# A change to a kernel

A Trainium2 kernel in raw Bass. Each change is traced through the code before it is run; then its result is given, and at the end why.

## The inputs

From the reference program:

~~~python
D_MODEL = 1024
BATCH = 1
SEQ = 512
DEPTH = 1
D_FF = 2816
RMS_EPS = 1e-6
N_DIR = 2
D_HYENA = 512
HYENA_ORDER = 2
HYENA_BANDS = 16
HYENA_EMB = 2 * HYENA_BANDS + 1
HYENA_FFN = 64
HYENA_MIN_DECAY = abs(math.log(1e-2)) / 1.5
HYENA_MAX_DECAY = abs(math.log(1e-2)) / 0.3
FILTER_EPS = 1e-6
D_RWKV = 512
RWKV_HEAD = 64
RWKV_HEADS = D_RWKV // RWKV_HEAD
DECAY_LORA = 64
AAA_LORA = 64
GATE_LORA = 160
GN_EPS = 64e-5
N_HY_IN = 3 * D_HYENA
N_RW_IN = 3 * D_RWKV + N_DIR * (DECAY_LORA + AAA_LORA) + GATE_LORA
N_GATE = 2 * D_MODEL
N_IN = N_HY_IN + N_RW_IN + N_GATE
DEPTH_2 = 2
N_A = DEPTH_2 // 2
N_B = DEPTH_2 - N_A
A_HEADS = 8
A_QK_DIM = D_MODEL // 2 // A_HEADS
A_V_DIM = D_MODEL // A_HEADS
A_QK_W = A_HEADS * A_QK_DIM
A_V_W = A_HEADS * A_V_DIM
A_IN_WIDTH = 2 * A_QK_W + A_V_W + 2 * A_HEADS + A_V_W
A_CHUNK = 128
B_HEADS = 8
B_Q_LORA = 384
B_KV_LORA = 256
B_NOPE = 128
B_ROPE = 64
B_V = 128
B_QBLOCK = 128
ROPE_THETA = 10000.0
D_FF_2 = 4 * D_MODEL
EPS = 1e-6
def setup_inputs(seed=0):
    out = dict(first_inputs(seed))
    for name, value in second_inputs(seed + 1).items():
        if name != "x":
            out[name + "_2"] = value
    return out
def setup_inputs(seed=0):
    import zlib
    import numpy as np
    out = dict(_drawn_inputs(seed))
    spreads = {}
    factors = {'rw_w2': 3.657,
     'rw_k_k': 5.124,
     'rw_k_a': 3.487,
     'rw_ln_w': 4.85,
     'rw_ln_b': 8.0,
     'ffn2_norm': 3.066,
     'norm_g_2': 3.071,
     'a_head_g_2': 8.0,
     'kv_ada_b_2': 3.66,
     'kv_norm_g_2': 8.0,
     'kv_latent_g_2': 8.0,
     'b_q_latent_g_2': 8.0}
    for name, (base, spread) in spreads.items():
        noise = np.random.default_rng([zlib.crc32(name.encode()), seed]).standard_normal(out[name].shape)
        drawn = base * np.exp(spread * noise) if base else spread * noise
        out[name] = __import__('jax').numpy.asarray(drawn.astype(out[name].dtype))
    for name, factor in factors.items():
        out[name] = (out[name] * factor).astype(out[name].dtype)
    return out
~~~

## The kernel

This version passes the check below. Parts that the changes do not touch are left out, as marked.

~~~python
import math
from contextlib import ExitStack
import numpy as np
import concourse.bass as bass
from concourse import mybir
F32 = mybir.dt.float32
F32R = mybir.dt.float32r
ACT = mybir.ActivationFunctionType
ALU = mybir.AluOpType
AX = mybir.AxisListType
P = 128
D = 1024
# ... lines 13 to 28 left out
LEVELS = 6
# ... lines 30 to 32 left out
A_HEADS = 8
A_QK = 64
# ... lines 35 to 69 left out
        self.sem, self.n = sem, 0
# ... lines 71 to 92 left out
        sem = stack.enter_context(nc.semaphore(name))
# ... lines 94 to 96 left out
def opened(nc, stack, tag, n=MOST_SEMAPHORES):
    Semaphores.room(nc, n)
    sb = lambda name, shape: stack.enter_context(nc.sbuf_tensor(f"{tag}_{name}", shape, F32))
    pb = lambda name, shape: stack.enter_context(nc.psum_tensor(f"{tag}_{name}", shape, F32))
    sem = lambda name: Semaphores.take(nc, stack, f"{tag}_{name}")
# ... lines 102 to 112 left out
        sb, pb, sem = opened(nc, s, "init")
# ... lines 114 to 176 left out
def norm_programs(nc, e, sb, pb, sem, src, n, hi, lo, gain, shift=None, scale=None, root=None,
# ... lines 178 to 236 left out
    def dve_parts(eng):
# ... lines 238 to 243 left out
        elif scale is not None:
# ... lines 245 to 266 left out
def cut_programs(nc, e, sb, pb, sem, src, n, hi, lo, scratch=None):
# ... lines 268 to 300 left out
        self.shift, self.scale, self.gate, self.onto = shift, scale, gate, onto
# ... lines 302 to 317 left out
def lay_out(steps, ahead=0):
# ... lines 319 to 323 left out
    for place, st in enumerate(steps):
        if isinstance(st, Gemm):
# ... lines 326 to 328 left out
            elif tokens:
# ... lines 330 to 335 left out
            for gi, js in enumerate(st.groups):
                banks = list(range(TT)) if tokens else [2 * (groups % 2) + t for t in range(len(js))]
                groups = 0 if tokens else groups + 1
                for i in range(n_cuts):
                    it = Item()
                    it.n, it.gemm, it.gi, it.js, it.banks, it.pair = len(items), st, gi, js, banks, pair
                    it.wide, it.use, it.tap = L if tokens else len(js) * P, [], []
# ... lines 343 to 392 left out
def ring_place(raw, it):
    return raw[:, it.n % 2, 0:(it.k1 - it.k0) * it.wide].rearrange("p (k n) -> p k n", n=it.wide)
def weights_of(it):
    st, ks = it.gemm, slice(it.k0, it.k1)
    at = it.gi * L if st.kind == "tokens" else it.js[0] * P
    return st.w.rearrange("(k p) n -> p k n", p=P)[:, ks, at:at + it.wide]
# ... lines 399 to 415 left out
def dense(nc, e, tag, steps, buf, guest=None, ahead=None):
    items = ahead.items if ahead else lay_out(steps)
    begun = ahead.n if ahead else 0
    gemms = [st for st in steps if isinstance(st, Gemm)]
    with ExitStack() as s:
        sb, pb, sem = opened(nc, s, tag, 40)
# ... lines 422 to 442 left out
        def slot(t, it):
            return t[:, it.n % 2, 0:(it.k1 - it.k0) * it.wide].rearrange("p (k n) -> p k n", n=it.wide)
        def following(it):
# ... lines 446 to 462 left out
        def wait_source(eng, st, k):
            if st.fed is not None:
# ... lines 465 to 467 left out
                elif st.fed.kind == "copy":
# ... lines 469 to 471 left out
            elif isinstance(st, Norm) and st.grown is not None:
# ... lines 473 to 477 left out
        def _(sp):
            if beside:
                beside.sync(sp, -1)
            for it in items[begun:]:
# ... lines 482 to 495 left out
        def _(pe):
# ... lines 497 to 503 left out
            def products(it):
# ... lines 505 to 524 left out
                elif it.fresh:
# ... lines 526 to 573 left out
            def spread_root(st):
# ... lines 575 to 577 left out
                for g in range(TT):
                    row = e.ident[:, 32 * g:32 * g + 1].to_broadcast([P, P])
# ... lines 580 to 596 left out
            for st in steps:
# ... lines 598 to 616 left out
                elif isinstance(st, Norm) and not st.known:
# ... lines 618 to 631 left out
        def _(act):
# ... lines 633 to 647 left out
            def take_out(it):
# ... lines 649 to 660 left out
                elif st.kind == "swiglu":
# ... lines 662 to 665 left out
                elif st.kind == "sqrelu":
# ... lines 667 to 671 left out
                elif st.kind == "tokens":
# ... lines 673 to 684 left out
                elif st.feeds is not None:
# ... lines 686 to 707 left out
            for st in steps:
                if isinstance(st, Gemm):
                    for it in st.items:
                        if it.last:
                            take_out(it)
                        if following(it) and not late(it):
                            upper(following(it))
# ... lines 715 to 724 left out
                elif started == 0 and not isinstance(st, Norm):
# ... lines 726 to 737 left out
                elif st.at_boundary and following(st.at_boundary):
                    upper(following(st.at_boundary))
        @block.vector
        def _(dve):
# ... lines 742 to 757 left out
            def take_out(it):
# ... lines 759 to 762 left out
                elif st.kind == "sqrelu":
                    for t, j in enumerate(it.js):
                        both_parts(it, t, it.banks[t], j, 0.0, ALU.max)
                elif st.kind == "add":
# ... lines 767 to 771 left out
                elif st.kind == "gate":
# ... lines 773 to 776 left out
                elif st.kind == "merge":
# ... lines 778 to 783 left out
                elif st.taps:
# ... lines 785 to 825 left out
            def factors(st):
# ... lines 827 to 829 left out
                elif st.gate is not None:
# ... lines 831 to 863 left out
            for st in steps:
                if isinstance(st, Gemm):
                    for i, it in enumerate(st.items):
                        if it.last:
                            take_out(it)
                        if following(it) and not late(it):
                            lower(following(it))
# ... lines 871 to 894 left out
                elif st.at_boundary and following(st.at_boundary):
                    lower(following(st.at_boundary))
# ... lines 897 to 899 left out
        def _(pool):
# ... lines 901 to 913 left out
            for st in steps:
# ... lines 915 to 924 left out
                elif st.kind == "onto":
# ... lines 926 to 954 left out
        sb, pb, sem = opened(nc, s, tag)
# ... lines 956 to 964 left out
def shape_tables():
    f32 = np.float32
    t = {"c_ident": np.eye(P, dtype=f32)}
# ... lines 968 to 1011 left out
def hyena_filter_mlp(nc, e, I, h2, filt, tables, norm, last):
    def programs(sb, pb, sem, links):
# ... lines 1014 to 1052 left out
        def dve(eng, at):
# ... lines 1054 to 1065 left out
            for part in (PI_A, PI_B, PI_C):
                then(eng, nc.vector.scalar_tensor_tensor(y[:, :], n[:, :], -part, y[:, :], ALU.mult, ALU.add))
# ... lines 1068 to 1080 left out
def hyena_spectra(nc, e, h2, filt, cos, sin, back_tables, spec, rcol):
    N = 2 * TT
    with ExitStack() as s:
        sb, pb, sem = opened(nc, s, "hys")
# ... lines 1085 to 1107 left out
        def _(pe):
# ... lines 1109 to 1121 left out
            def spectrum(o, j):
                m = o * 4 + j
                part, f = j // 2, j % 2
# ... lines 1125 to 1128 left out
                for t in range(TT):
                    last = nc.tensor.matmul(pk[:, m % 2, t // 2, :], (cos, sin)[part][:, t, f * P:(f + 1) * P],
                                            ab[o][part][:, t, :], start=t % 2 == 0, stop=t % 2 == 1)
# ... lines 1132 to 1183 left out
        def _(dve):
# ... lines 1185 to 1201 left out
            def take_out(o, j):
                m = o * 4 + j
                part, f = j // 2, j % 2
                dve.wait_ge(even_out, m + 1)
                dve.wait_ge(k_done, 2 * m + 2)
                ev, odd = even[:, m % 2, :], pk[:, m % 2, 1, :]
                nc.vector.scalar_tensor_tensor(spec[:, o, part, f, :], odd, 1.0 / L, ev, ALU.mult, ALU.add)\
                    .then_inc(k_out, 1)
                nc.vector.scalar_tensor_tensor(spec[:, o, part, 2 + f, :], odd, -1.0 / L, ev, ALU.mult, ALU.add)\
# ... lines 1211 to 1241 left out
def hyena_long_convs(nc, e, uc, z2, cos, sin, cosT, sinT, spec, rcol, ahead):
# ... lines 1243 to 1249 left out
    with ExitStack() as s:
        sb, pb, sem = opened(nc, s, "hyl")
# ... lines 1252 to 1272 left out
        def _(pe):
# ... lines 1274 to 1286 left out
            def forward(u, f):
                half = UNITS[u][1]
                pe.wait_ge(zt_ready, 2 * u + 2)
                for odd in range(2):
                    if u > 0:
                        if odd == 0:
# ... lines 1293 to 1295 left out
                    for part, table in enumerate((cos, sin)):
                        for i in range(M):
                            t = M * odd + i
                            last = nc.tensor.matmul(pf[:, f, odd, part * HALF:(part + 1) * HALF],
# ... lines 1300 to 1302 left out
            def backward(u, f):
                half = UNITS[u][1]
                for c in range(CT):
                    if f == 0 and u > 0:
                        pe.wait_ge(o_out, CT * (u - 1) + c + 1)
                    for odd in range(2):
                        pe.wait_ge(back_ready, 2 * (M * u + f) + odd + 1)
                        to = slice(odd * L // 2, (odd + 1) * L // 2)
                        for part, table in enumerate((cosT, sinT)):
                            last = nc.tensor.matmul(po[:, c, to], back[:, half, odd, part, f, c * P:(c + 1) * P],
                                                    table[:, f, to], start=f + odd + part == 0,
                                                    stop=f == M - 1 and odd == 1 and part == 1)
# ... lines 1315 to 1356 left out
        def _(dve):
            def chain(u, f):
# ... lines 1359 to 1364 left out
                odd = pf[:, f, 1, :].rearrange("p (a n) -> p a n", a=2)
                nc.vector.tensor_tensor(zf[:, 0, :, :], ev[:, f, :, :], odd, ALU.add).then_inc(zf_ready, 1)
                nc.vector.tensor_tensor(zf[:, 1, :, :], ev[:, f, :, :], odd, ALU.subtract).then_inc(zf_ready, 1)
# ... lines 1368 to 1446 left out
        last = nc.vector.tensor_copy(pick[:, c, 2 * c:2 * c + 2], e.heads[:, 0:P:CH])
# ... lines 1448 to 1450 left out
def rwkv_features(nc, e, I, rkv, lora, lw, a, g, kk, bonus, grown, tables):
# ... lines 1452 to 1455 left out
    with ExitStack() as s:
        sb, pb, sem = opened(nc, s, "rwf")
# ... lines 1458 to 1470 left out
        picked, spread_in, inv_ready, wide, kk_ready = sem("picked"), sem("spread_in"), sem("inv"), sem("wide"), sem("kk")
# ... lines 1472 to 1486 left out
        def _(pe):
# ... lines 1488 to 1493 left out
            for n, (kind, d, c) in enumerate(jobs):
                if n == 4:
# ... lines 1496 to 1499 left out
                    for i in range(RT):
                        nc.tensor.matmul(pn[:, i, :], spread[:, 2 * i:2 * i + 2, :], nrm[:, :], start=True, stop=True)\
                            .then_inc(wide, 1)
# ... lines 1503 to 1546 left out
        def _(dve):
# ... lines 1548 to 1560 left out
            for c in range(RT):
                dve.wait_ge(wide, c + 1)
# ... lines 1563 to 1566 left out
                then(nc.vector.scalar_tensor_tensor(kd[:, :].rearrange("p (q i) -> p q i", i=QL), a[:, 0, :, c, :], -2.0,
                                                    a[:, 1, :, c, :], ALU.add, ALU.add))
                then(nc.vector.scalar_tensor_tensor(kd[:, :], kd[:, :], col(e, "rw_k_a", c), krr[:, c, :],
                                                    ALU.mult, ALU.mult))
                if c >= 2:
                    dve.wait_ge(b_done, c - 1)
                nc.vector.scalar_tensor_tensor(rk[:, c % 2, :], krr[:, c, :], 2.0, kd[:, :], ALU.mult, ALU.add)\
                    .then_inc(rk_ready, 1)
                dve.wait_ge(rk_ready, c + 1)
            for c in range(RT):
                dve.wait_ge(b_done, c + 1)
                nc.vector.tensor_tensor(bonus[:, c, :], pn[:, c, :], v[:, c, :], ALU.mult).then_inc(b_out, 1)
QL = 128
QUARTERS = L // QL
QCH = QL // CH
BEATS = [(kind, k) for k in range(LEVELS - 1) for kind in ("both", 0, 1)]
def level_columns(t, k, odd):
    b = 2**k
    return t.rearrange("p m (g two b) -> p (m g) two b", two=2, b=b)[:, :, odd, :]
def rwkv_scan(nc, e, I, rkv, lw, a, kk, y, g, bonus, rest, reset, scan_mask, levels):
    r, k, v = rkv[:, 0:RT, :], rkv[:, RT:2 * RT, :], rkv[:, 2 * RT:3 * RT, :]
    units = [(0, n) for n in range(QUARTERS)] + [(1, n) for n in reversed(range(QUARTERS))]
    U, K = len(units), LEVELS - 1
    hs = [slice(0, CH), slice(CH, P)]
    with ExitStack() as s:
        sb, pb, sem = opened(nc, s, "rws", 45)
        inc, kd, kka = sb("inc", [P, RT * QL]), sb("kd", [P, RT, QL]), sb("kka", [P, RT, QL])
        ar = [sb(f"ar{i}", [P, RT, QCH, P]) for i in range(3)]
        pend = [sb(f"pend{i}", [P, RT, QCH]) for i in range(3)]
        kb = [sb(f"kb{i}", [P, RT, QCH, P]) for i in range(2)]
        gt = [sb(f"gt{i}", [P, RT, 2, QCH, P]) for i in range(2)]
        kbt, vu = ([sb(f"{n}{i}", [P, RT, QCH, P]) for i in range(2)] for n in ("kbt", "vu"))
        xt, ta, x = ([sb(f"{n}{i}", [P, RT * QCH, CH]) for i in range(2)] for n in ("xt", "ta", "x"))
        wm = sb("wm", [P, RT * QCH, CH])
        bv = [sb(f"bv{i}", [P, QCH, RT, CH]) for i in range(2)]
        state, rhs, grown = sb("state", [P, 2, RT, CH]), sb("rhs", [P, RT, CH]), sb("grown", [P, RT, CH])
        bank = [pb(f"bank{i}", [P, RT * QCH, CH]) for i in range(4)]
        pc = [pb(f"pc{i}", [P, L]) for i in range(2)]
        pm = [pb(f"pm{i}", [P, L]) for i in range(2)]
        biased = sem("biased")
        logs_done, exps_done, kd_done, scaled, steps = (sem("logs_done"), sem("exps_done"), sem("kd_done"),
                                                        sem("scaled"), sem("steps"))
        a_done, ta_out, at_out, begun, started = sem("a_done"), sem("ta_out"), sem("at_out"), sem("begun"), sem("started")
# ... lines 1610 to 1616 stand in the diff
        block = s.enter_context(nc.Block())
        of_unit = lambda t, u: t[:, :, units[u][1] * QL:(units[u][1] + 1) * QL]
        chunks = lambda t: t.rearrange("p c (n i) -> p c n i", n=QCH)
        inc3 = inc[:, :].rearrange("p (c i) -> p c i", c=RT)
        level = lambda up, k: levels[:, up * LEVELS + k, :].unsqueeze(1)
        group = lambda t, q: t[:, 4 * q:4 * q + 4, :]
        def bank_of(q, n):
            return bank[2 * q + n % 2][:, 0:4, :]
        def chunk_of(u, n):
            d = units[u][0]
            return 2 * u + n, (n if d == 0 else QCH - 1 - n)
        def zeros_before(g):
            return 1 + (g >= U)
        @block.gpsimd
        def _(pool):
            for u in range(U):
                d, n = units[u]
                au = a[:, d, n, :, :]
                if u > 0:
                    pool.wait_ge(scaled, u)
                for c in range(RT):
                    ins = nc.gpsimd.tensor_scalar(kd[:, c, :], au[:, c, :], col(e, "rw_k_a", c), col_at(rest, c),
                                                  ALU.mult, ALU.add)
                ins.then_inc(kd_done, 1)
                pool.wait_ge(kd_done, 3 * u + 1)
                nc.gpsimd.tensor_tensor(kd[:, :, :], kd[:, :, :], of_unit(k, u), ALU.mult).then_inc(kd_done, 1)
                nc.gpsimd.tensor_tensor(kka[:, :, :], of_unit(kk, u), au, ALU.mult).then_inc(kd_done, 1)
            for c in range(RT):
                pool.wait_ge(biased, c + 1)
                nc.gpsimd.tensor_tensor(bonus[:, c, :], bonus[:, c, :], g[:, c, :], ALU.mult)
        @block.tensor
        def _(pe):
            def chain(u, phase):
                n, ph = phase // 4, phase % 4
                g, ch = chunk_of(u, n)
                aru, gtu, kbu, vuu, xtu = ar[u % 3], gt[u % 2], kbt[u % 2], vu[u % 2], xt[u % 2]
                if ph == 0:
                    pe.wait_ge(state_ready, g + zeros_before(g))
                    for c in range(RT):
                        for hd in range(2):
                            last = nc.tensor.matmul(pc[0][hs[hd], c * CH:(c + 1) * CH], aru[hs[hd], c, ch, 0:CH],
                                                    state[hs[hd], g % 2, c, :], start=True, stop=True)
                    last.then_inc(r_done, 1)
                elif ph == 1:
# ... lines 1661 to 1663 left out
                    for c in range(RT):
                        for hd in range(2):
                            last = nc.tensor.matmul(pc[1][hs[hd], c * CH:(c + 1) * CH], xtu[hs[hd], c * QCH + ch, :],
                                                    rhs[hs[hd], c, :], start=True, stop=True)
                    last.then_inc(u_done, 1)
                elif ph == 2:
                    pe.wait_ge(u_top, g + 1)
                    pe.wait_ge(u_low, g + 1)
                    for c in range(RT):
                        for hd in range(2):
                            last = nc.tensor.matmul(pc[0][hs[hd], c * CH:(c + 1) * CH], kbu[:, c, ch, hs[hd]],
                                                    vuu[:, c, ch, hs[hd]], start=True, stop=True)
                    last.then_inc(grow_done, 1)
                else:
                    for c in range(RT):
                        for hd in range(2):
                            nc.tensor.matmul(pc[1][hs[hd], c * CH:(c + 1) * CH], vuu[:, c, ch, hs[hd]],
                                             gtu[:, c, hd, ch, CH:2 * CH], start=c == 0, stop=False)
                    for c in range(RT):
                        for hd in range(2):
                            last = nc.tensor.matmul(pc[1][hs[hd], c * CH:(c + 1) * CH], state[hs[hd], g % 2, c, :],
                                                    aru[hs[hd], c, ch, CH:2 * CH], start=False, stop=c == RT - 1)
                    last.then_inc(y_done, 1)
            def begin(u):
                pe.wait_ge(scaled, u + 1)
                if u > 0:
                    pe.wait_ge(v_out, 2 * u)
                for c in range(RT):
                    for ch in range(QCH):
                        for hd in range(2):
                            m = (c * QCH + ch) * CH
                            last = nc.tensor.matmul(pm[1][hs[hd], m:m + CH], kb[u % 2][hs[hd], c, ch, CH:P],
                                                    ar[u % 3][hs[hd], c, ch, 0:CH], start=True, stop=True)
                last.then_inc(a_done, 1)
                if u > 0:
                    pe.wait_ge(b_out, u)
                for c in range(RT):
                    for ch in range(QCH):
                        for hd in range(2):
                            m = (c * QCH + ch) * CH
                            last = nc.tensor.matmul(pm[0][hs[hd], m:m + CH], ar[u % 3][hs[hd], c, ch, 0:CH],
                                                    kb[u % 2][hs[hd], c, ch, CH:P], start=True, stop=True)
                last.then_inc(a_done, 1)
            def products(u, q):
                if q == 0:
                    pe.wait_ge(ta_out, u + 1)
                    pe.wait_ge(at_out, u + 1)
                else:
                    pe.wait_ge(k_out, 2 * u + 2)
                for i in range(4):
                    c, ch = 2 * q + i // QCH, i % QCH
                    for hd in range(2):
                        last = nc.tensor.matmul(pm[hd][:, i * P:(i + 1) * P], kb[u % 2][hs[hd], c, ch, :],
                                                ar[u % 3][hs[hd], c, ch, :], start=True, stop=True)
                        if i == 3:
                            last.then_inc(g_done, 1)
            def turned(u):
                for j in range(2):
                    pe.wait_ge(masked, 4 * u + j + 1)
                    for i in range(4):
                        last = nc.tensor.transpose(pm[j][:, i * P:(i + 1) * P], kb[u % 2][:, 2 * j + i // QCH, i % QCH, :],
                                                   e.ident[:, :])
                    last.then_inc(k_done, 1)
            def values(u):
                for j in range(2):
                    pe.wait_ge(masked, 4 * u + 3 + j)
                    for i in range(4):
                        at_v = units[u][1] * QL + (i % QCH) * CH
                        last = nc.tensor.transpose(pm[j][0:CH, i * P:(i + 1) * P],
                                                   v[:, 2 * j + i // QCH, at_v:at_v + CH], e.ident[:, :])
                    last.then_inc(v_done, 1)
            def added(u):
                pe.wait_ge(v_out, 2 * u + 2)
                for ch in range(QCH):
                    for c in range(RT):
                        for hd in range(2):
                            at_b = (ch * RT + c) * CH
                            last = nc.tensor.matmul(pm[0][hs[hd], at_b:at_b + CH], gt[u % 2][0:CH, c, hd, ch, 0:CH],
                                                    vu[u % 2][0:CH, c, ch, hs[hd]], start=True, stop=True)
                last.then_inc(b_done, 1)
            def right(u, kl, q):
                i = (u * K + kl) * 2 + q
                if kl == 0:
                    pe.wait_ge(started, u + 1)
                    if u > 0:
                        pe.wait_ge(t_out, i - 1)
                else:
                    pe.wait_ge(t_out, i - 1)
                for m in range(4):
                    for hd in range(2):
                        last = nc.tensor.matmul(bank_of(q, kl + 1)[hs[hd], m, :], group(ta[u % 2], q)[hs[hd], m, :],
                                                group(xt[u % 2], q)[hs[hd], m, :], start=True, stop=True)
                last.then_inc(w_done, 1)
            def left(u, kl, q):
                i = (u * K + kl) * 2 + q
# ... lines 1759 to 1775 stand in the diff
            keep_clock(nc, e, pc[0], 6)
            for u in range(U):
                for b, (kind, kl) in enumerate(BEATS):
                    if u > 0 and b < 8:
                        chain(u - 1, b)
                    if b == 4:
                        products(u, 0)
                    elif b == 6:
                        turned(u)
                    elif b == 8:
                        products(u, 1)
                    elif b == 9:
# ... lines 1788 to 1794 stand in the diff
                        right(u, kl, 1)
                    else:
                        left(u, kl, kind)
            for phase in range(8):
                chain(U - 1, phase)
        @block.scalar
        def _(act):
            def exps(u):
                act.wait_ge(logs_done, u + 1)
                if u >= 2:
                    act.wait_ge(g_done, 4 * (u - 1))
                    act.wait_ge(k_done, 2 * (u - 1))
                nc.scalar.activation(kb[u % 2][:, :, :, CH:P], chunks(inc3), ACT.Exp, scale=-LOG_DECAY_MAX)\
                    .then_inc(exps_done, 1)
                arx = ar[u % 3][:, :, :, 0:CH]
                nc.scalar.activation(arx, arx, ACT.Exp, scale=LOG_DECAY_MAX).then_inc(exps_done, 1)
                act.wait_ge(exps_done, 3 * u + 1)
                nc.scalar.activation(inc[:, :], inc[:, :], ACT.Exp, scale=LOG_DECAY_MAX).then_inc(exps_done, 1)
            def begun_out(u):
                act.wait_ge(a_done, 2 * u + 2)
                if u >= 2:
                    act.wait_ge(w_done, 2 * K * (u - 1))
                nc.scalar.activation(ta[u % 2][:, :, :], pm[0][:, :], ACT.Copy).then_inc(ta_out, 1)
            def turned_out(u):
                if u >= 2:
                    act.wait_ge(y_done, 2 * (u - 1))
                for j in range(2):
                    act.wait_ge(k_done, 2 * u + j + 1)
                    nc.scalar.activation(kbt[u % 2][:, 2 * j:2 * j + 2, :, :], pm[j][:, :], ACT.Copy).then_inc(k_out, 1)
            def values_out(u):
                for j in range(2):
                    act.wait_ge(v_done, 2 * u + j + 1)
                    nc.scalar.activation(vu[u % 2][0:CH, 2 * j:2 * j + 2, :, :], pm[j][0:CH, :], ACT.Copy)\
                        .then_inc(v_out, 1)
            def added_out(u):
                act.wait_ge(b_done, u + 1)
                if u >= 2:
                    act.wait_ge(r_out, 2 * (u - 1))
                nc.scalar.activation(bv[u % 2][:, :, :, :], pm[0][:, :], ACT.Copy).then_inc(b_out, 1)
            def solved(u, n):
                g, ch = chunk_of(u, n)
                act.wait_ge(u_done, g + 1)
                nc.scalar.activation(vu[u % 2][CH:P, :, ch, 0:CH], pc[1][0:CH, 0:RT * CH], ACT.Copy).then_inc(u_top, 1)
            exps(0)
            begun_out(0)
            for u in range(U):
                if u > 0:
                    solved(u - 1, 0)
                if u + 1 < U:
# ... lines 1844 to 1849 left out
                if u + 1 < U:
# ... lines 1851 to 1854 left out
            solved(U - 1, 0)
            solved(U - 1, 1)
        @block.vector
        def _(dve):
# ... lines 1859 to 1861 left out
            def logs(u, part):
                d, n = units[u]
                decay = lw[:, d, n, :, :]
                exc = ar[u % 3][:, :, :, 0:CH]
                if part == 0:
                    if u >= 3:
                        dve.wait_ge(y_done, 2 * (u - 2))
                    then(nc.vector.tensor_tensor_scan(inc[:, :], reset[:, :], decay.rearrange("p c i -> p (c i)"), 0.0,
                                                      ALU.mult, ALU.add))
                elif d == 0:
                    nc.vector.tensor_tensor(exc, chunks(inc3), chunks(decay), ALU.subtract).then_inc(logs_done, 1)
                else:
                    whole = chunks(inc3)[:, :, :, CH - 1:CH].to_broadcast([P, RT, QCH, CH])
                    then(nc.vector.tensor_tensor(exc, whole, chunks(inc3), ALU.subtract))
                    nc.vector.tensor_tensor(chunks(inc3), exc, chunks(decay), ALU.add).then_inc(logs_done, 1)
            def scale(u, part):
                aru, kbu = ar[u % 3], kb[u % 2]
                inv = kbu[:, :, :, CH:P]
                if part == 0:
                    dve.wait_ge(exps_done, 3 * u + 2)
                    nc.vector.scalar_tensor_tensor(aru[:, :, :, 0:CH], chunks(of_unit(kk, u)), -1.0,
                                                   aru[:, :, :, 0:CH], ALU.mult, ALU.mult)
                elif part == 1:
                    dve.wait_ge(exps_done, 3 * u + 3)
                    nc.vector.tensor_tensor(aru[:, :, :, CH:P], chunks(of_unit(r, u)), chunks(inc3), ALU.mult)
                elif part == 2:
                    dve.wait_ge(kd_done, 3 * u + 3)
                    if u >= 2:
                        dve.wait_ge(g_done, 4 * (u - 1))
                        dve.wait_ge(k_done, 2 * (u - 1))
                    nc.vector.tensor_tensor(kbu[:, :, :, 0:CH], chunks(kd[:, :, :]), inv, ALU.mult)
                    at_end = CH - 1 if units[u][0] == 0 else 0
                    nc.vector.tensor_copy(pend[u % 3][:, :, :].unsqueeze(3), chunks(inc3)[:, :, :, at_end:at_end + 1])
                else:
                    nc.vector.tensor_tensor(inv, chunks(kka[:, :, :]), inv, ALU.mult).then_inc(scaled, 1)
            def begin(u, part):
                d = units[u][0]
                wide = [P, RT * QCH, CH]
                eye = levels[:, 2 * LEVELS, :].unsqueeze(1).to_broadcast(wide)
                if part == 0:
                    dve.wait_ge(a_done, 2 * u + 1)
                    if u >= 2:
# ... lines 1904 to 1917 stand in the diff
                    dve.wait_ge(y_done, 2 * (u - 1))
                for hd in range(2):
                    dve.wait_ge(g_done, 4 * u + 2 * q + hd + 1)
                    mask = scan_mask[:, d, :].unsqueeze(1).unsqueeze(1).to_broadcast([P, 2, QCH, P])
                    nc.vector.tensor_tensor(gt[u % 2][:, 2 * q:2 * q + 2, hd, :, :],
                                            pm[hd][:, :].rearrange("p (c n i) -> p c n i", c=2, n=QCH), mask,
                                            ALU.mult).then_inc(masked, 1)
# ... lines 1925 to 1933 stand in the diff
                    .then_inc(w_out, 1)
            def update(u, kl, q):
                i = (u * K + kl) * 2 + q
                odd = 1 - units[u][0]
                xtq = level_columns(group(xt[u % 2], q), kl + 1, odd)
                dve.wait_ge(t_done, i + 1)
                if kl == 0:
                    dve.wait_ge(started, u + 1)
                else:
# ... lines 1943 to 1952 stand in the diff
                d, quarter = units[u]
                of4 = lambda t: t[:, 0:RT * CH].rearrange("p (c i) -> p c i", c=RT)
                if ph == 0:
                    dve.wait_ge(r_done, g + 1)
                    dve.wait_ge(b_out, u + 1)
                    if g > 0:
                        dve.wait_ge(u_done, g)
                    nc.vector.tensor_tensor(rhs[:, :, :], bv[u % 2][:, ch, :, :], of4(pc[0]), ALU.add).then_inc(r_out, 1)
                elif ph == 1:
                    dve.wait_ge(u_done, g + 1)
                    nc.vector.tensor_copy(vu[u % 2][CH:P, :, ch, CH:P], of4(pc[1])[CH:P, :, :]).then_inc(u_low, 1)
                elif ph == 2:
                    dve.wait_ge(grow_done, g + 1)
                    dve.wait_ge(state_ready, g + zeros_before(g))
                    nc.vector.tensor_tensor(grown[:, :, :], state[:, g % 2, :, :], of4(pc[0]), ALU.add)\
                        .then_inc(grown_ready, 1)
                    dve.wait_ge(grown_ready, g + 1)
                    if g > 0:
                        dve.wait_ge(y_done, g)
                    decay = pend[u % 3][:, :, ch:ch + 1].to_broadcast([P, RT, CH])
                    nc.vector.tensor_tensor(state[:, (g + 1) % 2, :, :], grown[:, :, :], decay, ALU.mult)\
                        .then_inc(state_ready, 1)
                else:
                    dve.wait_ge(y_done, g + 1)
                    t0 = quarter * QL + ch * CH
                    ys = y[:, :, t0:t0 + CH]
                    if d == 0:
                        nc.vector.tensor_copy(ys, of4(pc[1])).then_inc(y_out, 1)
                    else:
                        nc.vector.tensor_tensor(ys, ys, of4(pc[1]), ALU.add).then_inc(y_out, 1)
                    if g == U - 1:
                        dve.wait_ge(state_ready, g + 2)
                        nc.vector.memset(state[:, 0, :, :], 0.0).then_inc(state_ready, 1)
            nc.vector.memset(state[:, 0, :, :], 0.0).then_inc(state_ready, 1)
            logs(0, 0)
# ... lines 1988 to 1995 stand in the diff
                    if u > 0 and b < 8:
                        chain(u - 1, b)
                    if kind == "both":
                        middle(u, kl, 0)
                        middle(u, kl, 1)
                    else:
                        update(u, kl, kind)
                    if b < 2 and following:
                        logs(u + 1, b)
                    elif b == 4:
# ... lines 2006 to 2017 stand in the diff
    with ExitStack() as s:
        sb, pb, sem = opened(nc, s, "rwn")
        cen, sq, rs = sb("cen", [P, RT, L]), sb("sq", [P, RT, L]), sb("rs", [2 * RT, L])
        pick, spread = sb("pick", [P, RT, 2 * RT]), sb("spread", [2 * RT, 2 * RT, CH])
        ps, pv, wide = pb("ps", [P, 2, L]), pb("pv", [P, L]), pb("wide", [P, RT, L])
        m_done, cen_ready, sq_ready, v_done = sem("m_done"), sem("cen"), sem("sq"), sem("v_done")
        inv_ready, rs_ready, steps, arrived = sem("inv"), sem("rs_ready"), sem("steps"), sem("arrived")
        picked, spread_in, widened, weighted = sem("picked"), sem("spread_in"), sem("widened"), sem("weighted")
        block = s.enter_context(nc.Block())
        @block.sync
        def _(sp):
            load_spread(sp, I, spread).then_inc(spread_in, 16)
            ahead.load(sp, arrived)
            ahead.arrive(sp, arrived)
        @block.tensor
        def _(pe):
            for c in range(RT):
                if c >= 2:
                    pe.wait_ge(cen_ready, c - 1)
                nc.tensor.matmul(ps[:, c % 2, :], e.heads[:, :], y[:, c, :], start=True, stop=True).then_inc(m_done, 1)
            pe.wait_ge(picked, 2)
            for c in range(RT):
                pe.wait_ge(sq_ready, c + 1)
                last = nc.tensor.matmul(pv[0:2 * RT, :], pick[:, c, :], sq[:, c, :], start=c == 0, stop=c == RT - 1)
            last.then_inc(v_done, 1)
            keep_clock(nc, e, wide[:, RT - 1, :], 8)
            pe.wait_ge(spread_in, 16)
            pe.wait_ge(rs_ready, 1)
            for c in range(RT):
                nc.tensor.matmul(wide[:, c, :], spread[:, 2 * c:2 * c + 2, :], rs[:, :], start=True, stop=True)\
                    .then_inc(widened, 1)
        @block.scalar
        def _(act):
            for c in range(RT):
                act.wait_ge(cen_ready, c + 1)
                nc.scalar.activation(sq[:, c, :], cen[:, c, :], ACT.Square).then_inc(sq_ready, 1)
            act.wait_ge(inv_ready, 1)
            nc.scalar.activation(rs[:, :], rs[:, :], ACT.Sqrt).then_inc(rs_ready, 1)
        @block.vector
        def _(dve):
            st = Steps(steps)
            def then(ins):
# ... lines 2060 to 2076 left out
            for c in range(RT):
                dve.wait_ge(widened, c + 1)
                dve.wait_ge(weighted, c + 1)
                then(nc.vector.tensor_tensor(cen[:, c, :], cen[:, c, :], wide[:, c, :], ALU.mult))
# ... lines 2081 to 2097 left out
        sb, pb, sem = opened(nc, s, "columns")
# ... lines 2099 to 2110 left out
def mlstm_gates(nc, e, I, h, rows, ccol, cosr, sinr, beside, behind):
    H = A_HEADS
    def programs(sb, pb, sem, links):
# ... lines 2114 to 2127 left out
        def sync(sp, at):
# ... lines 2129 to 2131 left out
            begin = 2 * H * A_QK + A_HEADS * P
            for g in range(2):
                sp.dma_start(raw[:, :, 32 * g:32 * g + 32], I["a_w_in_2"][0, :, begin + g * H:begin + g * H + 32]
# ... lines 2135 to 2180 left out
        def dve(eng, at):
# ... lines 2182 to 2187 left out
            if at == first + 1:
# ... lines 2189 to 2193 left out
                for part in (PI_A, PI_B, PI_C):
                    then(eng, nc.vector.scalar_tensor_tensor(ang[:, :], n[:, :], -part, ang[:, :], ALU.mult, ALU.add))
# ... lines 2196 to 2209 left out
MH_GROUPS = ((0, 1, 2), (3, 4), (5, 6, 7))
MH_ROOTS = {(4, 0): 0, (6, 0): 1}
MH_TURNS = {(4, 2): 0, (5, 0): 1, (5, 2): 2, (6, 2): 3, (7, 0): 4}
def mlstm_heads(nc, e, I, qk, v, rows, ccol, out, og, ahead):
    H, W = A_HEADS, P + 1
    group_of = {h: g for g, hs in enumerate(MH_GROUPS) for h in hs}
    left = [h for h in range(H) if h not in MH_TURNS.values()]
    with ExitStack() as s:
        sb, pb, sem = opened(nc, s, "mh", 34)
# ... lines 2219 to 2242 left out
        def _(pe):
# ... lines 2244 to 2247 left out
            def scores(n):
                h, j = units[n]
                hs = slice(64 * (h % 2), 64 * (h % 2) + 64)
                if n >= 2:
                    pe.wait_ge(p_ready, n - 1)
                nc.tensor.matmul(pS[:, n % 2, j * P:L], qk[hs, H // 2 + h // 2, j * P:(j + 1) * P],
                                 qk[hs, h // 2, j * P:L], start=True, stop=True).then_inc(s_done, 1)
# ... lines 2255 to 2290 left out
        def _(act):
# ... lines 2292 to 2307 left out
            def root(g):
                hs = MH_GROUPS[g]
                act.wait_ge(inv_ready, g + 1)
                part = rs[:, hs[0]:hs[-1] + 1, :]
                nc.scalar.activation(part, part, ACT.Sqrt).then_inc(rs_ready, 1)
# ... lines 2313 to 2331 left out
        def _(dve):
# ... lines 2333 to 2335 left out
            def columns(h):
# ... lines 2337 to 2344 left out
                hs = MH_GROUPS[g]
                if h == hs[-1]:
                    part = rs[:, hs[0]:h + 1, :]
                    nc.vector.reciprocal(part, part).then_inc(inv_ready, 1)
            def scale(k):
                dve.wait_ge(rs_ready, group_of[k] + 1)
                d = outT[:, k, :, 0:P]
                nc.vector.tensor_tensor(d, d, rs[:, k, :].unsqueeze(2).to_broadcast([P, TT, P]), ALU.mult)\
                    .then_inc(scaled, 1)
# ... lines 2354 to 2409 left out
        last = nc.tensor.matmul(ps, wl(k), xh(k), start=False, stop=k == kt - 1)
# ... lines 2411 to 2414 left out
        sb, pb, sem = opened(nc, s, "ka", 34)
# ... lines 2416 to 2483 left out
def mla_keys_queries(nc, e, I, cp, split_kv, kv_norm, qp, q_norm, cosr, sinr, kn, v, qn, qr):
    H, KT = B_HEADS, Q_LORA // P
    KV, ROPES = H + 2 * TT, 4
    N = KV + ROPES + H
    (kh, kl), (vh, vl) = split_kv
    with ExitStack() as s:
        sb, pb, sem = opened(nc, s, "kq", 44)
# ... lines 2491 to 2509 left out
        def _(pe):
# ... lines 2511 to 2523 left out
            for n in range(H):
                bank_free(n)
                three_passes(nc, ps[:, n % 4, :], lambda k: kh[:, k, n, :], lambda k: kl[:, k, n, :], c(0), c(1), 2)\
# ... lines 2527 to 2549 left out
        def _(act):
# ... lines 2551 to 2557 left out
            for n in range(H):
# ... lines 2559 to 2563 left out
                elif n < 2 * KT:
# ... lines 2565 to 2602 left out
def mla_attention(nc, e, I, qn, qr, kn, kr, v, out, ahead):
    H = B_HEADS
    scale = (NOPE + ROPE) ** -0.5
    with ExitStack() as s:
        sb, pb, sem = opened(nc, s, "at")
# ... lines 2608 to 2717 left out
def mla_mixer(nc, e, I, cosr, sinr, cq, y):
    H = B_HEADS
# ... lines 2720 to 2743 left out
def mlp_steps(e, I, l, y, h, fed, sides=(None, None)):
    part = lambda i: e.ada[:, l, i * DT:(i + 1) * DT]
# ... lines 2746 to 2750 left out
    mixed = Norm(y, DT, gain(1), kind="onto", gate=part(2), onto=e.x[:, :, :], fed=fed)
    norm = Norm(e.x[:, :, :], DT, gain(2), dst=h, work=t, shift=part(3), scale=part(4), grown=mixed)
# ... lines 2753 to 2756 left out
    after = Norm(y, DT, gain(3), kind="onto", gate=part(5), onto=e.x[:, :, :], fed=down1)
    return [mixed, norm, up0, down0, up1, down1, after], after
def last_norm_and_store(nc, e, y, gate, gain, out):
    with ExitStack() as s:
        sb, pb, sem = opened(nc, s, "store")
        g, diag, wide = sb("g", [P, DT]), sb("diag", [P, DT, P]), sb("wide", [P, D])
        scaled, rows, sq = sb("scaled", [P, 2, D]), sb("rows", [P, TT, D]), sb("sq", [P, D])
        ms, sd, r = sb("ms", [P, TT]), sb("sd", [P, TT]), sb("r", [P, TT])
        py, px = pb("py", [P, 4, L]), pb("px", [P, 4, L])
# ... lines 2766 to 2797 left out
        def _(act):
# ... lines 2799 to 2802 left out
            nc.scalar.activation(wide[:, 0:L], px[:, 2, :], ACT.Copy).then_inc(gain_out, 1)
# ... lines 2804 to 2813 left out
        def _(dve):
            def scale(t):
                dve.wait_ge(squared, t + 1)
                if t >= 2:
                    dve.wait_ge(summed, t - 1)
                nc.vector.tensor_tensor(halves(scaled[:, t % 2, :]), two(py, t), halves(wide[:, :]), ALU.mult)\
                    .then_inc(scaled_out, 1)
            nc.vector.tensor_tensor(g[:, :], gate, gain, ALU.mult).then_inc(g_ready, 1)
            dve.wait_ge(gain_done, 1)
            nc.vector.tensor_copy(wide[:, L:D], px[:, 3, :]).then_inc(gain_out, 1)
# ... lines 2824 to 2841 left out
def program(nc, I, out):
    with ExitStack() as s:
# ... lines 2844 to 2883 left out
        H = A_HEADS
# ... lines 2885 to 2955 left out
~~~

## The check

Each version is built for the chip and then run in the instruction-level simulator with its race detector on. The run must end, and the outputs must be finite and agree with the reference within bounds. A version can fail by a data race, a semaphore race, a deadlock, NaN or inf, wrong values, a read of memory that it has not written, or a refusal by the build. The simulator fills memory that was never written with NaN and refuses most reads of bytes that still belong to an earlier tile.

## Change 1, to the kernel above

~~~diff
--- before.py
+++ after.py
@@ -1610,7 +1610,7 @@
         g_done, masked, k_done, k_out = sem("g_done"), sem("masked"), sem("k_done"), sem("k_out")
         v_done, v_out, b_done, b_out = sem("v_done"), sem("v_out"), sem("b_done"), sem("b_out")
         w_done, w_out, t_done, t_out = sem("w_done"), sem("w_out"), sem("t_done"), sem("t_out")
-        x_done, x_out = sem("x_done"), sem("x_out")
+        x_out = sem("x_out")
         r_done, r_out, u_done, u_top, u_low = sem("r_done"), sem("r_out"), sem("u_done"), sem("u_top"), sem("u_low")
         grow_done, grown_ready, state_ready = sem("grow_done"), sem("grown_ready"), sem("state_ready")
         y_done, y_out = sem("y_done"), sem("y_out")
@@ -1759,17 +1759,13 @@
                 pe.wait_ge(w_out, i + 1)
                 if kl > 0:
                     pe.wait_ge(x_out, (u * (K - 1) + kl - 1) * 2 + q + 1)
+                else:
+                    pe.wait_ge(begun, u + 1)
                 for m in range(4):
                     for hd in range(2):
                         last = nc.tensor.matmul(bank_of(q, kl)[hs[hd], m, :], group(x[u % 2], q)[hs[hd], m, :],
                                                 group(wm, q)[hs[hd], m, :], start=True, stop=True)
                 last.then_inc(t_done, 1)
-                if kl < K - 1:
-                    for m in range(4):
-                        for hd in range(2):
-                            last = nc.tensor.matmul(bank_of(q, kl + 1)[hs[hd], m, :], group(wm, q)[hs[hd], m, :],
-                                                    group(x[u % 2], q)[hs[hd], m, :], start=True, stop=True)
-                    last.then_inc(x_done, 1)
             pe.wait_ge(logs_done, 1)
             keep_clock(nc, e, pc[0], 6)
             begin(0)
@@ -1788,7 +1784,7 @@
                         values(u)
                     elif b == 10:
                         added(u)
-                    elif b == 12 and u + 1 < U:
+                    elif b == 11 and u + 1 < U:
                         begin(u + 1)
                     if kind == "both":
                         right(u, kl, 0)
@@ -1904,14 +1900,12 @@
                         dve.wait_ge(u_done, 2 * (u - 1))
                     nc.vector.tensor_tensor(xt[u % 2][:, :, :], pm[1][:, :].rearrange("p (m i) -> p m i", i=CH),
                                             level(1 - d, 0).to_broadcast(wide), ALU.mult).then_inc(at_out, 1)
-                    dve.wait_ge(ta_out, u + 1)
-                    nc.vector.tensor_tensor(x[u % 2][:, :, :], ta[u % 2][:, :, :], level(d, 0).to_broadcast(wide), ALU.mult)\
-                        .then_inc(begun, 1)
+                elif part == 1:
+                    dve.wait_ge(at_out, u + 1)
+                    nc.vector.tensor_tensor(xt[u % 2][:, :, :], xt[u % 2][:, :, :], eye, ALU.add).then_inc(started, 1)
                 else:
-                    dve.wait_ge(at_out, u + 1)
-                    nc.vector.tensor_tensor(xt[u % 2][:, :, :], xt[u % 2][:, :, :], eye, ALU.add)
-                    dve.wait_ge(begun, u + 1)
-                    nc.vector.tensor_tensor(x[u % 2][:, :, :], x[u % 2][:, :, :], eye, ALU.add).then_inc(started, 1)
+                    dve.wait_ge(started, u + 1)
+                    nc.vector.transpose(x[u % 2][:, :, :], xt[u % 2][:, :, :]).then_inc(begun, 1)
             def mask_out(u, q):
                 d = units[u][0]
                 if u >= 2:
@@ -1925,9 +1919,7 @@
             def middle(u, kl, q):
                 i = (u * K + kl) * 2 + q
                 dve.wait_ge(w_done, i + 1)
-                if kl > 0:
-                    dve.wait_ge(x_done, (u * (K - 1) + kl - 1) * 2 + q + 1)
-                elif u > 0:
+                if i >= 2:
                     dve.wait_ge(t_done, i - 1)
                 nc.vector.tensor_tensor(group(wm, q), bank_of(q, kl + 1),
                                         level(1 - units[u][0], kl + 1).to_broadcast([P, 4, CH]), ALU.mult)\
@@ -1943,10 +1935,8 @@
                     dve.wait_ge(t_out, i - 1)
                 nc.vector.tensor_tensor(xtq, xtq, level_columns(bank_of(q, kl), kl + 1, odd), ALU.add).then_inc(t_out, 1)
                 if kl < K - 1:
-                    xq = level_columns(group(x[u % 2], q), kl + 1, 1 - odd)
-                    dve.wait_ge(x_done, (u * (K - 1) + kl) * 2 + q + 1)
-                    nc.vector.tensor_tensor(xq, xq, level_columns(bank_of(q, kl + 1), kl + 1, 1 - odd), ALU.add)\
-                        .then_inc(x_out, 1)
+                    dve.wait_ge(t_out, i + 1)
+                    nc.vector.transpose(group(x[u % 2], q), group(xt[u % 2], q)).then_inc(x_out, 1)
             def chain(u, phase):
                 n, ph = phase // 4, phase % 4
                 g, ch = chunk_of(u, n)
@@ -1988,8 +1978,8 @@
             logs(0, 1)
             for part in range(4):
                 scale(0, part)
-            begin(0, 0)
-            begin(0, 1)
+            for part in range(3):
+                begin(0, part)
             for u in range(U):
                 following = u + 1 < U
                 for b, (kind, kl) in enumerate(BEATS):
@@ -2006,12 +1996,12 @@
                         mask_out(u, 0)
                     elif b == 8:
                         mask_out(u, 1)
-                    elif 8 < b < 12 and following:
-                        scale(u + 1, b - 8)
-                    elif b > 12 and following:
-                        begin(u + 1, b - 13)
-                    if b == 7 and following:
-                        scale(u + 1, 0)
+                    elif 5 < b < 8 and following:
+                        scale(u + 1, b - 6)
+                    elif 8 < b < 11 and following:
+                        scale(u + 1, b - 7)
+                    elif b > 11 and following:
+                        begin(u + 1, b - 12)
             for phase in range(8):
                 chain(U - 1, phase)
 def rwkv_group_norm(nc, e, I, y, bonus, g, ahead):
~~~

### Trace

1. The diff, hunk by hunk.
   - Semaphore `x_done` goes.
   - PE `left`: for kl = 0 a wait on `begun`; the second product group into `bank_of(q, kl + 1)` goes.
   - PE: `begin(u + 1)` moves from beat 12 to 11, touching pm[0] and pm[1].
   - DVE `begin`: three parts. The wait on `ta_out` and the masked multiply from `ta` to `x` go; `x` comes from `nc.vector.transpose` of `xt`.
   - DVE `middle`: waits `t_done` when i >= 2.
   - DVE `update`: `x` is a transpose of `xt`.
   - DVE start and beat schedule: `scale` at beats 6, 7, 9, 10; `begin` at 12, 13, 14.

2. Does a Vector transpose give the needed matrix? `xt` is [128, 8, 64], and each head needs a 64x64 transpose. The Trainium skill's VectorE page says this path transposes 32x32 blocks independently, in place in the grid. LEVELS = 6, so K = 5. At kl = 0 the matrix has blocks of 2. After update kl = 3, level 4 (b = 16), blocks are 32 wide. `x` is refreshed only while `kl < K - 1`, so its last refresh holds 32-wide diagonal blocks and zeros elsewhere. The 64-wide merge at kl = 4 is never transposed, so blockwise transposition suffices.

3. Is x equal to the transpose of xt in value? pm[1] is kb.T ar and pm[0] is ar.T kb, transposes of each other; masks `level(1 - d, 0)` and `level(d, 0)` mirror. The old second product, wm.T x, is the transpose of x.T wm. The invariant holds at each level. Both operands are F32 SBUF tensors with the same partition start.

4. Counts in `update`. For u = 0, kl = 0, q = 0: i = 0, the add makes `t_out` 1, the wait is 1, then `x_out` is 1. `left(0, 1, 0)` waits (0 + 0)*2 + 0 + 1 = 1. For u = 1, kl = 2, q = 1: i = 15, `t_out` wait 16, `x_out` reaches (4 + 2)*2 + 2 = 14; `left(1, 3, 1)` waits (4 + 2)*2 + 2 = 14. At u = 7, kl = 4, no `x_out` is raised. These match.

5. Hazards on `x`, `wm` and the banks. The transpose writes x after `t_done` >= i + 1, so `left` has finished reading. `middle` with i = 2 waits `t_done` 1, the read of wm by left(0, 0, 0). `right` for kl = 1 writes `bank_of(q, 2)` after `t_out` i - 1, which is past the update that read bank_of(q, 0). `left` at kl writes `bank_of(q, kl)` after w_out i + 1, past the previous middle's read. The next write of xt follows a `t_done` whose `left` waited `x_out` or `begun`, so the transpose's read is finished too.

6. Beat moves. At b = 10 DVE runs `scale(u + 1, 3)`, raising `scaled` to u + 2; PE `begin(u + 1)` at b = 11 waits u + 2, `v_out` 2u + 2 and `b_out` u + 1. `added(u)` was issued at b = 10, so ACT can supply b_out. DVE part 0 at b = 12 waits a_done 2(u + 1) + 1, supplied from b = 11. Scale parts 0 and 1 at beats 6 and 7 need `exps_done`. The ACT placement of `exps(u + 1)` is left out; the old code already needed that call's second increment by b = 7, and its third follows in the same call after only a wait on the first. Nothing printed makes a cycle.

7. The removed block in DVE `begin` also carried a wait: `dve.wait_ge(ta_out, u + 1)`. What relied on it? ACT `begun_out(u)` writes `ta[u % 2]` and increments `ta_out`. PE `right(u, 0, q)` at b = 0 reads `group(ta[u % 2], q)`. Its waits are `pe.wait_ge(started, u + 1)` and, for u > 0, `t_out`. Before the change, DVE passed `ta_out` >= u + 1 before raising `started`, so `started` implied ta was written.

8. Now trace u = 0. PE `begin(0)` raises a_done to 1 after pm[1], then 2 after pm[0]. ACT waits a_done 2 and copies pm[0] to ta[0]. DVE waits a_done 1, writes xt, raises `at_out`, adds eye, raises `started` to 1. No DVE wait touches ta_out. PE then passes `started` 1 and issues `right(0, 0, 0)`, which reads ta[0]. Is another wait in between? The PE lines after `begin(0)` are `keep_clock`, then the loop; at b = 0 neither `chain` nor `products` runs. PE's only wait on `ta_out` is in `products(u, 0)` at b = 4, after four beats of use. The new `begun` wait in `left` follows a transpose of xt only, and `left` comes after `right` anyway. So nothing orders ACT's write with PE's read.

9. A middle unit, u = 3: PE begin(3) waits `scaled` 4, `v_out` 6, `b_out` 3, all before begun_out(3) writes ta[1]. At b = 0, `chain(2, 0)` waits `state_ready`, which comes from DVE's chain and does not wait on ta_out(4). `t_out` i - 1 refers to unit 2. The gap is also open here, and at u = 7. ta[u % 2] at u >= 2 holds an older unit's matrix, so an early read would give stale values; at u = 0 it would meet unwritten bytes.

10. How likely is an actual early read? ACT needs one copy of 512 elements after a_done 2; DVE needs two full passes after a_done 1. Timing probably lands ta first, so values may be right. The order is still only a coincidence between ACT and PE, since `started` no longer certifies ACT's write of `ta`, and a race detector looks at that ordering.

11. Weighing: transpose arithmetic, counts, bank reuse and beat order close. The unordered pair on `ta` is present on every schedule, first at unit 0, beat 0. The forecast is a data race between the ACT copy into ta and the PE read in `right`, ahead of any NaN or wrong value.

Verdict before the run: it fails with a data race (chance of passing: 5 in 100).

### Result

The version failed with a data race.

~~~text
RaceCondition: Single-core race (core 0)
READ(rws_ta0) without proper synchronization with prior op WRITE(rws_ta0) which is Activation instruction #164, but this READ is only synchronized with Activation instructions through #163.
Prior Instruction I-7094 : ACT Activation wait:S[rws_a_done]>=2 out=[dt.float32@rws_ta0_set:[[512, 128], [1, 512]]] in=[dt.float32@rws_pm0_set:[[512, 128], [1, 512]], 0, 1, 0] func=ActivationFunctionType.Copy  update:S[rws_ta_out]++1
Current Instruction I-4141 :  PE Matmult wait:S[rws_started]>=1 out=[dt.float32@rws_bank1_set:[[512, 64], [1, 64]]] in=[dt.float32@rws_xt0_set:[[512, 64], [1, 64]], dt.float32@rws_ta0_set:[[512, 64], [1, 64]]] start_tensor_calc=True stop_tensor_calc=True tile_size=(64, 64) tile_position=(0, 0) 
~~~

## Trying a fix

Step 8 found it: the prior WRITE is `begun_out(0)` filling `rws_ta0` and raising `rws_ta_out`; the READ is `right(0, 0, 0)` into `rws_bank1`, holding only `rws_started` >= 1. PE must itself wait `ta_out` >= u + 1; DVE no longer reads `ta`.

~~~diff
--- before.py
+++ after.py
@@ -1746,4 +1746,5 @@
                 if kl == 0:
                     pe.wait_ge(started, u + 1)
+                    pe.wait_ge(ta_out, u + 1)
                     if u > 0:
                         pe.wait_ge(t_out, i - 1)
~~~

The new wait orders every unit's first read of `ta` after ACT's copy; later levels follow in PE order. ACT raises `ta_out` in unit order and needs only `a_done` and older `w_done` counts, already issued before `right(u, 0, 0)`, so no cycle appears. The remaining risk is a second fault hidden behind the stop at unit 0: the three-dimensional Vector transposes, or left-out ACT lines around the moved beats. Counts and bank reuse close, so passing is likely. Chance of passing: 86 in 100.

The patched version passed the check.

The run confirms that the one wait closes the race, and that no second fault shows in the simulator; the patched version was not run on a chip. It cures the fault and adds only order that the read of `ta` needs, giving up no part of the change. The `ta_out` wait in `products(u, 0)` at beat 4 is now redundant. No other printed place needs mending. That the left-out ACT lines might hide a fault was the forecast's guess; none showed.

## Why change 1 failed

The rule is in the failing message and in the Trainium skill's architecture overview: engines run in parallel and synchronise only through semaphores, and unsynced access to the same memory is a real hazard.

Before the change, `dve.wait_ge(ta_out, u + 1)` stood ahead of the raise of `started`, so a tensor engine past `started` also knew that `ta` was written.

A chip could read `ta` early, so it too is exposed; how often is not run.

The trace in hindsight. The forecast of the trace was right. Steps 7 and 8 decided it and hold. Step 6 rests partly on the left-out placement of `exps`, and step 10's "Timing probably lands ta first" is a guess. The patched version keeps the transposes, counts and beat moves, so its pass settles the doubts of steps 2 to 6 in the simulator only. Step 9's later units were not reached in the failing version; the same repair line covers them with `u + 1`.

To carry over. When a change deletes a wait, for example because its own engine no longer reads the value, list what that wait also ordered: another engine may have relied on it through a semaphore raised afterwards, as `right` relied on `started` for `ta`.
